# A change to a kernel

A Trainium2 kernel in Tile. Each change is traced through the code before it is run; then its result is given, and at the end why.

## The inputs

From the reference program:

~~~python
D_MODEL = 1024
BATCH = 1
SEQ = 1024
DEPTH = 2
GRID_W = 64
CTX_LEN = 256
N_MIXERS = 2
N_A = (DEPTH + N_MIXERS - 1) // N_MIXERS
N_B = DEPTH // N_MIXERS
LAST_CTX_READER = (DEPTH - 1) - ((DEPTH - 1) % N_MIXERS)
ALPHA = (2 * DEPTH) ** 0.25
BETA = (8 * DEPTH) ** -0.25
GLA_HEADS = 4
GLA_DK = D_MODEL // 2
GLA_DV = D_MODEL
GLA_DK_HEAD = GLA_DK // GLA_HEADS
GLA_DV_HEAD = GLA_DV // GLA_HEADS
GLA_RANK = 16
GLA_GATE_NORM = 16.0
GLA_CHUNK = GRID_W
GLA_Q_SCALE = GLA_DK_HEAD ** -0.5
GLA_CTX_COLS = GLA_DK + GLA_DV + 2 * GLA_RANK
GLA_IN = GLA_CTX_COLS + GLA_DK + GLA_DV
GM_WIDTH = 3 * D_MODEL
GM_GROUPS = 4
GM_CHUNK = 128
GM_ROWS_PER_CHUNK = GM_CHUNK // GRID_W
FFN_HIDDEN = -(-8 * D_MODEL // (3 * 256)) * 256
kernel_name = 'hybrid_gla_gmlp_prefix_dit'
_drawn_inputs = setup_inputs
def setup_inputs(seed: int = 0) -> dict:
    key = jax.random.key(seed)
    ks = jax.random.split(key, 24)
    D = D_MODEL
    def nrm(k, shape, s):
        return jax.random.normal(k, shape, jnp.float32) * s
    return {
        'x': nrm(ks[0], (BATCH, SEQ, D), 1.0),
        'c': nrm(ks[1], (BATCH, D), 1.0),
        'ctx': nrm(ks[2], (BATCH, CTX_LEN, D), 1.0),
        'c_ctx': nrm(ks[3], (D,), 1.0),
        'mod_w': nrm(ks[4], (DEPTH, D, 6 * D), 0.5 * D ** -0.5),
        'mod_b': nrm(ks[5], (DEPTH, 6 * D), 0.02),
        'ln_g': 1.0 + nrm(ks[6], (DEPTH, 2, D), 0.02),
        'ln_b': nrm(ks[7], (DEPTH, 2, D), 0.02),
        'gla_w_in': nrm(ks[8], (N_A, D, GLA_IN), D ** -0.5),
        'gla_w_decay': nrm(ks[9], (N_A, 2, GLA_RANK, GLA_DK), GLA_RANK ** -0.5),
        'gla_b_decay': 1.0 + nrm(ks[10], (N_A, 2, GLA_DK), 0.1),
        'gla_norm_g': 1.0 + nrm(ks[11], (N_A, GLA_DV_HEAD), 0.02),
        'gla_w_out': nrm(ks[12], (N_A, GLA_DV, D), BETA * GLA_DV ** -0.5),
        'gm_w_in': nrm(ks[13], (N_B, D, 2 * GM_WIDTH), D ** -0.5),
        'gm_ln_g': 1.0 + nrm(ks[14], (N_B, GM_WIDTH), 0.02),
        'gm_ln_b': nrm(ks[15], (N_B, GM_WIDTH), 0.02),
        'gm_w_s': nrm(ks[16], (N_B, GM_GROUPS, GM_CHUNK, GM_CHUNK), GM_CHUNK ** -0.5),
        'gm_b_s': 1.0 + nrm(ks[17], (N_B, GM_CHUNK, GM_GROUPS), 0.02),
        'gm_w_out': nrm(ks[18], (N_B, GM_WIDTH, D), BETA * GM_WIDTH ** -0.5),
        'ffn_w_gate': nrm(ks[19], (DEPTH, D, FFN_HIDDEN), D ** -0.5),
        'ffn_w_up': nrm(ks[20], (DEPTH, D, FFN_HIDDEN), D ** -0.5),
        'ffn_w_down': nrm(ks[21], (DEPTH, FFN_HIDDEN, D), BETA * FFN_HIDDEN ** -0.5),
    }
def setup_inputs(seed=0):
    import zlib
    import numpy as np
    out = dict(_drawn_inputs(seed))
    spreads = {}
    factors = {'ctx': 6.738,
     'c_ctx': 8.0,
     'mod_b': 4.215,
     'gla_w_decay': 4.64,
     'gla_b_decay': 8.0,
     'gla_norm_g': 39.487,
     'gm_ln_g': 47.88,
     'gm_ln_b': 50.073,
     'gm_b_s': 51.106}
    for name, (base, spread) in spreads.items():
        noise = np.random.default_rng([zlib.crc32(name.encode()), seed]).standard_normal(out[name].shape)
        drawn = base * np.exp(spread * noise) if base else spread * noise
        out[name] = __import__('jax').numpy.asarray(drawn.astype(out[name].dtype))
    for name, factor in factors.items():
        out[name] = (out[name] * factor).astype(out[name].dtype)
    return out
~~~

## The kernel

This version passes the check below. Parts that the changes do not touch are left out, as marked.

~~~python
import math
from contextlib import ExitStack
import concourse.bass as bass
import concourse.tile as tile
from concourse import mybir
from concourse._compat import with_exitstack
F32 = mybir.dt.float32
F32R = mybir.dt.float32r
U32 = mybir.dt.uint32
NOSYNC = mybir.DependencyInfo(mybir.DependencyClass.NoSync, mybir.DependencyReason.DATA)
AF = mybir.ActivationFunctionType
ALU = mybir.AluOpType
P = 128
D = 1024
NF = D // P
T = 1024
NT = T // P
LC = 256
NH = 4
DKH = 128
DVH = 256
RANK = 16
GATE_NORM = 16.0
CTX_COLS = 512 + 1024 + 32
HID = 2816
NHID = HID // P
GMW = 3072
NGM = GMW // P
GMG = 4
DEPTH = 2
ALPHA = (2 * DEPTH) ** 0.25
Q_SCALE = DKH ** -0.5
LN_EPS = 1e-5
RMS_EPS = 1e-6
FB = 6
NV = (3, 7)
FS = 2
FR = 10
BG = 2
EARLY = 4
# ... lines 41 to 47 stand in the diff
AHEAD = 17
LEAD = 3
LEADV = 2
# ... lines 51 to 57 stand in the diff
    tc: tile.TileContext,
    x, c, ctx_in, c_ctx, mod_w, mod_b, ln_g, ln_b,
    gla_w_in, gla_w_decay, gla_b_decay, gla_norm_g, gla_w_out,
    gm_w_in, gm_ln_g, gm_ln_b, gm_w_s, gm_b_s, gm_w_out,
    ffn_w_gate, ffn_w_up, ffn_w_down,
    cst, tri, msk,
    out,
):
    nc = tc.nc
    V = nc.vector
    S = nc.scalar
    G = nc.gpsimd
    PSUM = bass.MemoryType.PSUM
    DRAM = bass.MemoryType.DRAM
    cp = ctx.enter_context(tc.tile_pool(name="cp", bufs=1))
    rp = ctx.enter_context(tc.tile_pool(name="rp", bufs=6))
    wp = ctx.enter_context(tc.tile_pool(name="wp", bufs=6))
    zp = ctx.enter_context(tc.tile_pool(name="zp", bufs=33))
    sp = ctx.enter_context(tc.tile_pool(name="sp", bufs=8))
    kp = ctx.enter_context(tc.tile_pool(name="kp", bufs=7))
    tpool = ctx.enter_context(tc.tile_pool(name="tp", bufs=10))
    pm = ctx.enter_context(tc.tile_pool(name="pm", bufs=4, space=PSUM))
    pa = ctx.enter_context(tc.tile_pool(name="pa", bufs=4, space=PSUM))
    dr = ctx.enter_context(tc.tile_pool(name="dr", bufs=1, space=DRAM))
    cnt = [0]
    def nm(s):
        cnt[0] += 1
        return f"{s}_{cnt[0]}"
    def R(shape=(P, D), dt=F32):
        return rp.tile(list(shape), dt, tag="r", name=nm("raw"))
    def W(shape, dt=F32R):
        return wp.tile(list(shape), dt, tag="w", name=nm("w"))
    def Z(shape=(P, D), dt=F32, name="z"):
        return zp.tile(list(shape), dt, tag="z", name=nm(name))
    def SS(shape=(P, 512), dt=F32, name="s"):
        return sp.tile(list(shape), dt, tag="s", name=nm(name))
    def KK(shape=(P, P), dt=F32, name="k"):
        return kp.tile(list(shape), dt, tag="k", name=nm(name))
    def TT(n=8, name="t"):
        return tpool.tile([P, n], F32, tag="t", name=nm(name))
    def PM(shape=(P, 512)):
        return pm.tile(list(shape), F32, tag="pm", name=nm("pm"))
    def PA(shape=(P, 512)):
        return pa.tile(list(shape), F32, tag="pa", name=nm("pa"))
    def f32(ap):
        return ap.bitcast(F32)
    def sub_lo(lo, src, hi):
        V.tensor_tensor(out=lo, in0=src, in1=f32(hi), op=ALU.subtract)
    def mm3(ps, lhs, rhs, first, last):
        nc.tensor.matmul(ps, lhsT=lhs[0], rhs=rhs[0], start=first, stop=False)
        nc.tensor.matmul(ps, lhsT=lhs[0], rhs=rhs[1], start=False, stop=False)
        nc.tensor.matmul(ps, lhsT=lhs[1], rhs=rhs[0], start=False, stop=last)
    def mmf(ps, lhsT, rhs, first=True, last=True):
        nc.tensor.matmul(ps, lhsT=lhsT, rhs=rhs, start=first, stop=last)
# ... lines 112 to 126 left out
    ps = PA()
# ... lines 128 to 132 left out
    V.tensor_scalar(norm_col, norm_col, -0.5, None, op0=ALU.mult)
    def ada_acc(i, n):
        acc = Z(name="ada")
        brow = R()
        nc.sync.dma_start(brow[0:1, :], mod_b[i:i + 1, n * D:(n + 1) * D])
        for kt in range(NF):
            sc = cols0[:, 2 * kt:2 * kt + 1]
            raw = R()
            nc.sync.dma_start(raw, mod_w[i, kt * P:(kt + 1) * P, n * D:(n + 1) * D])
            if kt == 0:
                V.tensor_scalar(acc, raw, sc, None, op0=ALU.mult)
                V.tensor_tensor(out=acc[0:1, :], in0=acc[0:1, :], in1=brow[0:1, :], op=ALU.add)
            else:
                V.scalar_tensor_tensor(acc, raw, sc, acc, op0=ALU.mult, op1=ALU.add)
            if kt < NF - 1:
                yield
        return acc
    box = {}
    pending = []
    def background(steps):
        for _ in range(steps):
            if not pending:
                return
            try:
                next(pending[0])
            except StopIteration:
                pending.pop(0)
    def ada_col(acc, dst):
        ps = PA()
        for f in range(NF):
            mmf(ps[:, f:f + 1], acc[:, f * P:(f + 1) * P], ones[:, 0:1])
        V.tensor_copy(dst, ps[:, 0:NF])
    def ada_row(key, i, n):
        acc = yield from ada_acc(i, n)
        d = dr.tile([1, D], F32, name="row_" + key)
        for hh in range(2):
            sl = slice(hh * 512, (hh + 1) * 512)
            ps = PA()
            mmf(ps, ones, acc[:, sl])
            row = SS(name="grow")
            S.copy(row[0:1, :], ps[0:1, :])
            nc.sync.dma_start(d[:, sl], row[0:1, :])
        box[key] = d[0, :]
# ... lines 176 to 178 left out
    def next_cols(key, i, s, li, n_sh, n_sc):
        Sc, Bc = col_tile("S" + key), col_tile("B" + key)
# ... lines 181 to 183 left out
        V.tensor_scalar(Sc, Sc, 1.0, None, op0=ALU.add)
        t = TT(name="lb")
        o = 48 + (i * 2 + s) * 8
        V.tensor_tensor(out=t[:, 0:NF], in0=cols1[:, o:o + 8], in1=Sc, op=ALU.mult)
        V.tensor_tensor(out=Bc, in0=Bc, in1=t[:, 0:NF], op=ALU.add)
        V.scalar_tensor_tensor(Sc, Sc, -0.5, cols1[:, 32 + o:40 + o], op0=ALU.mult, op1=ALU.mult)
        box[key] = (Sc, Bc)
# ... lines 191 to 193 left out
    for n in range(2):
        rows, sums = PM(), Z((P, 2, 512), name="ada")
        for kt in range(NF):
            raw = R()
            nc.sync.dma_start(raw, mod_w[0, kt * P:(kt + 1) * P, n * D:(n + 1) * D])
            mmf(rows[0:2, :], cols0[:, 2 * kt:2 * kt + 2], raw[:, 0:512], kt == 0, kt == NF - 1)
            for cond in range(2):
                sc = cols0[:, 2 * kt + cond:2 * kt + cond + 1]
                if kt == 0:
                    V.tensor_scalar(sums[:, cond, :], raw[:, 512:1024], sc, None, op0=ALU.mult)
                else:
                    V.scalar_tensor_tensor(sums[:, cond, :], raw[:, 512:1024], sc, sums[:, cond, :],
                                           op0=ALU.mult, op1=ALU.add)
        mrow = SS(name="mrow")
        S.copy(mrow[0:2, :], rows[0:2, :])
        ps = PA((P, NF, 2))
# ... lines 210 to 213 left out
        for cond in range(2):
            V.tensor_tensor(out=(B0, S0)[n][cond], in0=ps[:, :, cond], in1=cols0[:, 18 + n * 8:26 + n * 8], op=ALU.add)
            if n == 1:
                V.tensor_scalar(S0[cond], S0[cond], 1.0, None, op0=ALU.add)
# ... lines 218 to 223 left out
    ps = PA()
    nc.tensor.transpose(ps[:, 0:112], vec1[0:112, :], ident[0:112, 0:112])
    V.tensor_copy(cols1, ps[:, 0:112])
    def new_a(half):
        return [[Z((P, 2, 512), F32R, "a") for _ in range(4)] for _ in range(2)]
    def make_a(src, Sc, Bc, dst, n):
        w = n * P
        for f in range(NF):
            ps = PA((P, w))
            for t in range(n):
                nc.tensor.transpose(ps[:, t * P:(t + 1) * P], src[t][:, f * P:(f + 1) * P], ident)
            av = SS((P, w), name="av")
            S.activation(av, ps, AF.Identity, scale=Sc[:, f:f + 1], bias=Bc[:, f:f + 1])
            hi, lo = dst(f)
            V.tensor_copy(hi, av)
            V.tensor_tensor(out=lo, in0=av, in1=f32(hi), op=ALU.subtract)
    A = [None, None]
    def a_dst(half):
        return lambda f: (A[half][0][f // 2][:, f % 2, :], A[half][1][f // 2][:, f % 2, :])
# ... lines 243 to 247 left out
    def a_dst2(tp):
        half, o = tp // 2, (tp % 2) * 256
        return lambda f: tuple(A[half][p][f // 2][:, f % 2, o:o + 256] for p in range(2))
    def load2(src, tp):
        ts = []
# ... lines 253 to 271 left out
    def w_col(w, c0):
        raw = R((P, NF, P))
        nc.sync.dma_start(raw, w[:, c0:c0 + P].rearrange("(k p) c -> p k c", p=P))
        hi, lo = W((P, NF, P)), W((P, NF, P))
# ... lines 276 to 278 left out
    def w_blk(w, c0):
        his, los = [], []
        for g in range(2):
# ... lines 282 to 284 left out
            hi, lo = W((P, 4, 256)), W((P, 4, 256))
# ... lines 286 to 290 left out
    def w_down(w, j, grow, after=None, early=False):
        raw = Z(name="wraw") if early else R()
        load = nc.sync.dma_start(raw, w[j * P:(j + 1) * P, :])
        if early:
            queue_after(load, after)
        G.tensor_tensor(out=raw, in0=raw, in1=grow, op=ALU.mult)
        hi, lo = Z(dt=F32R, name="wd"), Z(dt=F32R, name="wd") if early else W((P, D))
        queue_after(S.copy(hi, raw), after)
        sub_lo(lo, raw, hi)
        return hi, lo
    def queue_after(ins, after):
        if after is not None:
            tc.add_manual_dep(ins.ins, after.ins.name, NOSYNC, reason="slot order")
        return ins
# ... lines 305 to 331 left out
    def load_set(name, after):
        pre = S.preload_act_table_set(name)
        tc.add_manual_dep(pre.ins, after.ins.name, NOSYNC, reason="table set")
# ... lines 335 to 339 left out
    raw = R((P, NF, 32))
# ... lines 341 to 349 left out
        V.tensor_tensor(out=dst[64:96, :], in0=ps[64:96, :], in1=f32(dst[64:96, :]), op=ALU.subtract)
# ... lines 351 to 354 left out
    for half in range(2):
        ps = PM()
# ... lines 357 to 374 left out
    raw = R()
# ... lines 376 to 382 left out
    KQ = {}
    def qk_proj(c0, scale, key, half, ctile=None):
        tiles = KQ.setdefault(key, [None] * 4)
        for q in range(2):
            tiles[half * 2 + q] = Z((P, NH, 256), name=key)
        for h in range(NH):
# ... lines 389 to 391 left out
            for q in range(2):
                dst = tiles[half * 2 + q][:, h, :]
                src = ps[:, q * 256:(q + 1) * 256]
# ... lines 395 to 427 left out
    for _ in qk_proj(0, 1.0, "k", 1, kc):
        background(BG)
    ps = PM((P, LC))
    proj_col(ps, wa_v, ac_rhs)
    stack(ASC, ps, LC)
    for _ in v_proj(1, True):
        background(BG)
    def gates(d, stk, o):
        ps = PM()
# ... lines 437 to 439 left out
        after_set(S.activation(u, u, AF.Exp, scale=-1.0), expln)
        S.activation(u, u, AF.Ln, bias=1.0)
        V.scalar_tensor_tensor(u, ps, 0.0, u, op0=ALU.min, op1=ALU.subtract)
        g = Z((P, 2, 512), F32R, "g")
        S.copy(g[:, 0, :], u)
        G.tensor_tensor(out=g[:, 1, :], in0=u, in1=f32(g[:, 0, :]), op=ALU.subtract)
        return g
    def cums(ps, g, h, tmat):
        nc.tensor.matmul(ps, lhsT=g[:, 0, h * P:(h + 1) * P], rhs=tmat, start=True, stop=False)
        nc.tensor.matmul(ps, lhsT=g[:, 1, h * P:(h + 1) * P], rhs=tmat, start=False, stop=True)
# ... lines 450 to 469 left out
    def chain(steps):
        def decay(s):
            s["g"] = gates(s["d"], s["stk"], s["o"])
        def keys(s):
            tmat, s["e0"], s["dl"] = ((TFK, 2, 1), (TBK, 0, 128))[s["d"]]
            E = s["E"] = Z((P, 4, 256), name="E")
            for hp in range(2):
# ... lines 477 to 479 left out
                hs = slice(hp * 2, hp * 2 + 2)
# ... lines 481 to 491 left out
        def state(s):
            old, new, E = s["old"](), Z((P, NH, 256), name="S"), s["E"]
# ... lines 494 to 515 left out
        V.tensor_scalar(v, ss, scale, eps, op0=ALU.mult, op1=ALU.add)
# ... lines 517 to 529 left out
        V.scalar_tensor_tensor(y, w, 3.0, y, op0=ALU.subtract, op1=ALU.mult)
# ... lines 531 to 541 left out
    def stage1(n):
# ... lines 543 to 548 left out
        E = W((P, 8, P), F32)
# ... lines 550 to 555 left out
        V.tensor_tensor(out=Q[:, 1:4:2, :], in0=E[:, 1:4:2, :], in1=kh.to_broadcast([P, 2, P]), op=ALU.mult)
        V.tensor_tensor(out=Q[:, 4:6, :], in0=E[:, 4:6, :], in1=qh.to_broadcast([P, 2, P]), op=ALU.mult)
        G.tensor_tensor(out=Q[:, 6:7, :], in0=E[:, 6:7, :], in1=kh, op=ALU.mult)
# ... lines 559 to 567 left out
        V.tensor_tensor(out=X, in0=px[:, 0, :], in1=diag2, op=ALU.mult)
# ... lines 569 to 593 left out
        S.activation(junk, oh, AF.Square, accum_out=tk["ssq"][:, h:h + 1])
# ... lines 595 to 600 left out
    def row_tile(src, scale, after=None):
        row = Z(name="row")
        if scale == 1.0:
            queue_after(nc.sync.dma_start(row, src.partition_broadcast(P)), after)
            return row
        raw = R()
        nc.sync.dma_start(raw, src.partition_broadcast(P))
        queue_after(S.activation(row, raw, AF.Copy, scale=scale), after)
        return row
    def og_weights(fs, early=False):
        return [w_down(gla_w_out[0], f, box["g1t"], None, early) for f in fs]
    def og_lhs(fs, hl):
        for f in fs:
            hl.append([Z((P, T), F32R, "ogT") for _ in range(2)])
        for half in range(2):
            for f, h in zip(fs, hl):
# ... lines 617 to 619 left out
                sl = slice(half * 512, (half + 1) * 512)
# ... lines 621 to 624 left out
    def og_ops(fs):
        hl = []
        wds = box["wd0"] if fs[0] == 0 else og_weights(fs)
# ... lines 628 to 638 left out
                og["first"], og["steps"] = og_ops(OGB[0])
# ... lines 640 to 656 left out
    slots = chain(steps)
    fwd = forward()
    done, item = 0, 0
    for work in (qk_proj(CTX_COLS, Q_SCALE, "q", 1), qk_proj(0, 1.0, "k", 0), v_proj(0, False),
                 qk_proj(CTX_COLS, Q_SCALE, "q", 0)):
        for _ in work:
# ... lines 663 to 673 left out
    for _ in fwd:
        pass
    DT0, DT1, MT = PM, PA, PA
    def down_tok(t, lhs, wds):
        res = []
        for ch in range(2):
            ps = (DT0, DT1)[ch]()
            n = len(wds)
            for j in range(n):
                mm3(ps, lhs(j, t), [w[:, ch * 512:(ch + 1) * 512] for w in wds[j]], j == 0, j == n - 1)
            res.append(ps)
        return res
    def add_acc(acc, pss):
        for ch in range(2):
            sl = slice(ch * 512, (ch + 1) * 512)
            V.tensor_tensor(out=acc[:, sl], in0=acc[:, sl], in1=pss[ch], op=ALU.add)
    def stats_tok(acc):
        st = kp.tile([P, 2, 6], F32, tag="st", name=nm("st"))
        for ch in range(2):
            V.bn_stats(out=st[:, ch, :], in_=acc[:, ch * 512:(ch + 1) * 512])
        mv = TT(name="mv")
        V.bn_aggr(out=mv[:, 0:2], in_=st)
        return mv[:, 0:1], rstd(mv[:, 1:2], 1, 1.0, LN_EPS, True)
    TB, KR = {}, {}
    def new_op(name):
        TB[name] = [[Z((P, 2, 512), F32R, "t" + name.lower()) for _ in range(2)] for _ in range(2)]
    def turned(src, f):
        ps = MT()
        for t in range(4):
            nc.tensor.transpose(ps[:, t * P:(t + 1) * P], src[t][:, f * P:(f + 1) * P], ident)
        return ps
    def make_first(src, Sc, Bc):
        for g, name in enumerate(("B11", "B21")):
            new_op(name)
            KR[g] = [Z((P, 2, 512), F32, "kr") for _ in range(2)]
            for f in range(4):
                ff = g * 4 + f
                S.activation(KR[g][f // 2][:, f % 2, :], turned(src, ff), AF.Identity,
                             scale=Sc[:, ff:ff + 1], bias=Bc[:, ff:ff + 1])
                if f % 2:
                    hi, lo = [TB[name][p][f // 2] for p in range(2)]
                    S.copy(hi, KR[g][f // 2])
                    V.tensor_tensor(out=lo, in0=KR[g][f // 2], in1=f32(hi), op=ALU.subtract)
                    yield
    def make_second(src, Sc, Bc):
        for name in ("T1", "T2", "T3", "B22", "T4"):
            TB[name] = [[None] * 2 for _ in range(2)]
        for f in range(4):
            bs = []
            for g in range(2):
                ff = g * 4 + f
                bv = SS(name="bv")
                S.activation(bv, turned(src, ff), AF.Identity, scale=Sc[:, ff:ff + 1], bias=Bc[:, ff:ff + 1])
                bs.append(bv)
            k1, k2 = bs
            o1, o2 = [KR[g][f // 2][:, f % 2, :] for g in range(2)]
            t1, t2, t3 = [SS(name=n) for n in ("ta", "tb", "tc")]
            sub = ALU.subtract
            def split(name, v, e):
                for p in range(2):
                    if f % 2 == 0:
                        TB[name][p][f // 2] = Z((P, 2, 512), F32R, "t" + name.lower())
                hi, lo = [TB[name][p][f // 2][:, f % 2, :] for p in range(2)]
                S.copy(hi, v)
                e.tensor_tensor(out=lo, in0=v, in1=f32(hi), op=sub)
            V.tensor_tensor(out=t1, in0=k1, in1=o1, op=sub)
            V.tensor_tensor(out=t2, in0=k2, in1=t1, op=sub)
            split("T2", t2, V)
            split("T1", t1, V)
            V.tensor_tensor(out=t3, in0=k2, in1=k1, op=sub)
            V.tensor_tensor(out=t2, in0=o2, in1=t2, op=sub)
            split("T3", t3, G)
            split("B22", k2, G)
# ... lines 747 to 755 left out
    def w_ops(first, second, s3, split, lead):
        a11, a12 = first()
        sub, add = ALU.subtract, ALU.add
        yield split(a11)
        if lead:
            yield split(a12)
        a21, a22 = second()
        s3 = s3()
        G.tensor_tensor(out=s3, in0=a11, in1=a21, op=sub)
        V.tensor_tensor(out=a21, in0=a21, in1=a22, op=add)
        V.tensor_tensor(out=a11, in0=a21, in1=a11, op=sub)
        yield split(a11)
        yield split(a21)
        if not lead:
            yield split(a12)
        G.tensor_tensor(out=a12, in0=a12, in1=a11, op=sub)
        yield split(s3)
        yield split(a12)
        yield split(a22)
    slow = []
    def hp():
        return tc.high_priority(30)
    def step():
        if slow:
            slow[0] -= 1
            if slow[0] < 0:
                slow[0] = slow[2] - 1
                if next(slow[1], 1) == 1:
                    slow.clear()
    def run_units(units, lead):
        gens = [u[0](True) for u in units[:lead]] or [units[0][0](False)]
        rs, xss = [{} for _ in units], [{} for _ in units]
        def prod(n, p, op):
            _, product, acc_of, _ = units[n]
            xs, r = xss[n], rs[n]
            new = p[2] not in xs
            if new:
                xs[p[2]] = acc_of(p[2])
            product(xs[p[2]], op, p[1], new)
            step()
            def piece(k):
                r[k] = [SS(name=k) for _ in xs[p[2]]]
                return zip(r[k], xs[p[2]])
            with hp():
                if p is P1:
                    for d, q in piece("p1"):
                        box["p1"] = S.copy(d, q)
                elif p is P6 or p is P7:
                    for (d, q), b in zip(piece("u2" if p is P6 else "u3"), r["p1"]):
                        V.tensor_tensor(out=d, in0=b, in1=q, op=ALU.add)
                elif p is P5:
                    for d, q in piece("e"):
                        S.copy(d, q)
        ops = [next(g) for g in gens]
        yield
        if lead:
            nxt = []
            for n in range(lead):
                prod(n, P1, ops[n])
                nxt.append(next(gens[n]))
            for n in range(lead):
                prod(n, P2, nxt[n])
            ops = []
            yield
        gen = gens[0]
        for n, (_, _, _, use) in enumerate(units):
            follow = None
            if n + 1 < len(units):
                follow = gens[n + 1] if n + 1 < lead else units[n + 1][0](False)
            new = []
            prods = REST if n < lead else PROD
            while len(ops) < len(prods):
                ops.append(next(gen))
            for m, p in enumerate(prods):
                prod(n, p, ops[m])
                if follow is not None and (n + 1 >= lead or m < 5):
                    new.append(next(follow))
            ops, gen = new, follow
            use(xss[n], rs[n])
            yield
    def unit_col(w, c0, use):
        def operands(lead):
            raws = []
            def load():
                for g in range(2):
                    raw = R((P, 4, 256))
                    nc.sync.dma_start(
                        raw, w[g * 512:(g + 1) * 512, c0:c0 + 256].rearrange("(k p) c -> p k c", p=P))
                    raws.append(raw)
                return [raw[:, :, 0:P] for raw in raws]
            return w_ops(load, lambda: [raw[:, :, P:256] for raw in raws], lambda: SS((P, 4, P), name="s3"),
                         split, lead)
        def split(src):
            op = W((P, 2, 4, P))
            S.copy(op[:, 0], src)
            sub_lo(op[:, 1], src, op[:, 0])
            return op
        def product(ps, op, i, first):
            for kt in range(4):
                for n, (a, b) in enumerate(((0, 0), (0, 1), (1, 0))):
                    nc.tensor.matmul(ps[0], lhsT=op[:, a, kt, :], rhs=t_op(i, kt, b),
                                     start=first and kt == 0 and n == 0, stop=kt == 3 and n == 2,
                                     skip_group_check=True)
        return operands, product, lambda x: [(PM, PM, PA)[x]()], use
    def half(t, w):
        return t[:, w * 512:(w + 1) * 512]
    def act_blocks(func, ga, gb, xs, r):
        S.activation(half(ga, 0), xs[0][0], func)
        V.tensor_tensor(out=half(gb, 0), in0=r["p1"][0], in1=xs[1][0], op=ALU.add)
        last = G.tensor_tensor(out=half(gb, 1), in0=r["u3"][0], in1=r["e"][0], op=ALU.add)
        V.tensor_tensor(out=half(ga, 1), in0=r["u2"][0], in1=xs[2][0], op=ALU.add)
        S.activation(half(ga, 1), half(ga, 1), func)
        S.activation(gb, gb, func)
        return last
    def mul_blocks(ga, gb, xs, r):
        def mul(e, dst, in1):
            e.tensor_tensor(out=dst, in0=dst, in1=in1, op=ALU.mult)
        mul(V, half(ga, 0), xs[0][0])
        for k, x, g, w in (("p1", 1, gb, 0), ("u2", 2, ga, 1)):
            t = r[k][0]
            V.tensor_tensor(out=t, in0=t, in1=xs[x][0], op=ALU.add)
            mul(V, half(g, w), t)
# ... lines 878 to 886 stand in the diff
            mean, y = stats_tok(a)
            if t in NV:
                V.tensor_scalar(a, a, mean, y, op0=ALU.subtract, op1=ALU.mult)
                return
            my = TT(name="my")[:, 0:1]
            V.scalar_tensor_tensor(my, mean, -1.0, y, op0=ALU.mult, op1=ALU.mult)
            S.activation(a, a, AF.Identity, scale=y, bias=my)
        def finish(half):
            ts = range(half * 4, half * 4 + 4)
            yield from (make_first, make_second)[half]([acc[t] for t in ts], *box[key])
            for t in ts:
                nc.sync.dma_start(xn_d[t * P:(t + 1) * P, :], acc[t])
        return norm, finish
    def finish_out(after):
        grow, brow = row_tile(ln_g[1, 1], -0.5, after), row_tile(ln_b[1, 1], 1.0, after)
        def norm(a, t):
            mean, y = stats_tok(a)
            cuts = 2 if t == NT - 1 else 1
            for n in range(cuts):
                w = D // cuts
                sl = slice(n * w, (n + 1) * w)
                V.scalar_tensor_tensor(a[:, sl], a[:, sl], mean, grow[:, sl], op0=ALU.subtract, op1=ALU.mult)
                V.scalar_tensor_tensor(a[:, sl], a[:, sl], y, brow[:, sl], op0=ALU.mult, op1=ALU.add)
                nc.sync.dma_start(out[0, t * P:(t + 1) * P, sl], a[:, sl])
        return norm, lambda half: iter(())
    def last_block(run, js, finish, units):
        run(js, range(4), True)
        first = finish(0)
        for n, t in enumerate(range(4, NT)):
            next(first, None)
            if n == 0:
                next(units, None)
            run(js, [t], True)
        for _ in first:
            pass
        second = finish(1)
        slow.extend([DELAY, second, GAP])
        next(units, None)
        slow.clear()
        for _ in second:
            pass
        for _ in units:
            pass
    def residual(i, s, xn_d):
        def start(after):
            grow = row_tile(ln_g[i, s], -0.5 * ALPHA, after)
            for t in range(NT):
                acc[t] = Z(name="acc")
                queue_after(nc.sync.dma_start(acc[t], xn_d[t * P:(t + 1) * P, :]), after)
                V.tensor_tensor(out=acc[t], in0=acc[t], in1=grow, op=ALU.mult)
# ... lines 937 to 988 stand in the diff
        lhs, wds, first = ops
        for t in ts:
            pss = down_tok(t, lhs, wds)
            if first:
                xt = R()
                nc.sync.dma_start(xt, x[0, t * P:(t + 1) * P, :])
                acc[t] = Z(name="acc")
                for ch in range(2):
                    sl = slice(ch * 512, (ch + 1) * 512)
                    V.scalar_tensor_tensor(acc[t][:, sl], xt[:, sl], ALPHA, pss[ch], op0=ALU.mult, op1=ALU.add)
            else:
                add_acc(acc[t], pss)
            if last:
                norm(acc[t], t)
    def ffn_units(i, h_d, steps):
        tiles = {}
        def gate(u):
            def use(xs, r):
                tiles[u] = [Z(name="gate"), Z(name="gate")]
                box["last"] = act_blocks(AF.Silu, *tiles[u], xs, r)
            return unit_col(ffn_w_gate[i], u * 256, use)
# ... lines 1010 to 1024 stand in the diff
        pass
    op = og["first"]
    for fs in OGB[1:]:
        nxt, steps = og_ops(fs)
        for t in range(NT):
            og_run(op, [t])
            for _ in range(2 * (t + 1) * len(fs) // NT - 2 * t * len(fs) // NT):
                next(steps)
        op = nxt
    pending += later[EARLY:]
    last_block(og_run, op, finish, ffn_units(0, h0_d, FBG))
# ... lines 1036 to 1042 stand in the diff
        def load(g, o):
            raw = R((P, 4, 256))
            nc.sync.dma_start(raw, w[g * 512:(g + 1) * 512, c0 + o:c0 + o + 256].rearrange("(k p) c -> p k c", p=P))
            return raw
        def operands(lead):
            return w_ops(lambda: [load(0, 0), load(1, 0)], lambda: [load(0, 256), load(1, 256)],
                         lambda: Z((P, 4, 256), name="s3"), split, lead)
        def split(src):
            hi, lo = W((P, 4, 256)), W((P, 4, 256))
            S.copy(hi, src)
            sub_lo(lo, src, hi)
            return hi, lo
        def product(ps, op, i, first):
            for h in range(2):
                for q in range(2):
                    o, t = ps[h][:, q * 256:(q + 1) * 256], h * 2 + q
                    for kt in range(4):
                        for n, (a, b) in enumerate(((0, 0), (0, 1), (1, 0))):
                            nc.tensor.matmul(o, lhsT=t_op(i, kt, b)[:, t * P:(t + 1) * P], rhs=op[a][:, kt, :],
                                             start=first and q == 0 and kt == 0 and n == 0, stop=kt == 3 and n == 2,
                                             skip_group_check=True)
        def use(xs, r):
            for n in range(2):
                for w_ in range(2):
                    vt = Z((P, 2, 2, 256), name="gv")
                    q3 = lambda t: t.rearrange("p (s c) -> p s c", s=2)
                    if w_ == 0:
                        S.activation(vt[:, :, 0, :], q3(xs[0][n]), AF.Gelu)
                        V.tensor_tensor(out=vt[:, :, 1, :], in0=q3(r["p1"][n]), in1=q3(xs[1][n]), op=ALU.add)
                        S.activation(vt[:, :, 1, :], vt[:, :, 1, :], AF.Gelu)
                    else:
                        V.tensor_tensor(out=vt[:, :, 0, :], in0=q3(r["u2"][n]), in1=q3(xs[2][n]), op=ALU.add)
                        G.tensor_tensor(out=vt[:, :, 1, :], in0=q3(r["u3"][n]), in1=q3(r["e"][n]), op=ALU.add)
# ... lines 1076 to 1079 left out
                    nc.sync.dma_start(
                        gv_d[t0 * P:(t0 + 2) * P, c0 - GMW:c0 - GMW + 512].rearrange("(q p) c -> p q c", p=P),
# ... lines 1082 to 1085 left out
        x1 = PA if vb == 0 else PM
        return operands, product, lambda x: [(PM, x1, PA)[x]() for _ in range(2)], use
    mv = cp.tile([P, NT, 2], F32, name="gmv")
    gr = cp.tile([P, 2, NT], F32, name="grs")
    bs_col = cp.tile([P, GMG], F32, name="bs_col")
    nc.sync.dma_start(bs_col, gm_b_s[0])
    per_g = NGM // GMG
    gm, vhs = {}, {}
    def v_stats():
        for t in range(NT):
            V.bn_aggr(out=mv[:, t, :], in_=gst[:, t])
        V.tensor_scalar(gr[:, 0, :], rstd(mv[:, :, 1], NT, 1.0, LN_EPS, True), -0.5, None, op0=ALU.mult)
        V.scalar_tensor_tensor(gr[:, 1, :], mv[:, :, 0], -1.0, gr[:, 0, :], op0=ALU.mult, op1=ALU.mult)
    def spatial_load(g):
        raw = gm[g] = KK(name="gw")
        nc.sync.dma_start(raw, gm_w_s[0, g])
    def spatial_turn(g):
        ps = PA((P, P))
# ... lines 1104 to 1106 left out
        V.tensor_scalar(dg, ident, bs_col[:, g:g + 1], None, op0=ALU.mult)
        gm[g] = [wT, dg]
    def spatial_rows(g):
        wT, dg = gm[g]
        ps = PA((P, 2, P))
        mmf(ps[:, 0, :], ones, wT)
        mmf(ps[:, 1, :], ones, dg)
        rows = [KK(name="rows") for _ in range(2)]
        for q in range(2):
            V.tensor_copy(rows[q], ps[:, q, :])
        gm[g] = [wT] + rows
    def v_load(ct):
        vh = vhs[ct] = Z((P, NT, P))
        nc.sync.dma_start(vh, gv_d[:, ct * P:(ct + 1) * P].rearrange("(t p) c -> p t c", p=P))
    def v_norm(ct):
        vh = vhs[ct]
        for t in range(NT):
            S.activation(vh[:, t, :], vh[:, t, :], AF.Identity, scale=gr[:, 0, t:t + 1], bias=gr[:, 1, t:t + 1])
    def ready(u, g):
        if g is not None:
            spatial_turn(g)
        v_norm(2 * u)
        yield
        if g is not None:
# ... lines 1131 to 1139 stand in the diff
        bias = KK(name="bias")
        V.scalar_tensor_tensor(bias, rs, cols1[:, 24 + ct:25 + ct], rb,
                               op0=ALU.mult, op1=ALU.add)
        for half in range(2):
            pv = PA((P, 4, P))
            for q in range(4):
                mmf(pv[:, q, :], vh[:, half * 4 + q, :], wT)
            s = SS((P, 4, P), name="sv")
            V.scalar_tensor_tensor(s, pv, cols1[:, ct:ct + 1],
                                   bias.unsqueeze(1).to_broadcast([P, 4, P]), op0=ALU.mult, op1=ALU.add)
            sl = slice(half * 512, (half + 1) * 512)
            G.tensor_tensor(out=gu[:, sl], in0=gu[:, sl], in1=s.rearrange("p a c -> p (a c)"), op=ALU.mult)
    def v_next(u):
        if u == GMW // 256:
            return
        g = 2 * u // per_g if u == 0 else (2 * u + 2) // per_g
        g = g if g not in gm and g < GMG else None
        v_load(2 * u)
        v_load(2 * u + 1)
        if g is not None:
            spatial_load(g)
        slow.extend([VDEL, ready(u, g), 2])
    def unit_u(u):
        def use(xs, r):
            ga, gb = Z(name="gu"), Z(name="gu")
# ... lines 1165 to 1178 stand in the diff
        'gla_b_decay', 'gla_norm_g', 'gla_w_out', 'gm_w_in', 'gm_ln_g', 'gm_ln_b', 'gm_w_s', 'gm_b_s',
        'gm_w_out', 'ffn_w_gate', 'ffn_w_up', 'ffn_w_down']
_OUTS = [((1, T, D), 'float32')]
def _consts():
    import numpy as np
    i = np.arange(P)
    eye = np.eye(P, dtype=np.float32)
    cst = np.concatenate([eye, 1.0 + eye, np.ones((P, P), np.float32)], 1).astype(np.float32)
    j, k = i[:, None], i[None, :]
    m = P // 2
    def f(a):
        return a.astype(np.float32) / np.float32(GATE_NORM)
    t1f, t4f = f(j <= k), f(j > k)
    t2f = t1f - f(j <= m - 1)
    t1b, t4b = f(j >= k), f(j < k)
    t2b = t1b - f(j >= m)
    tri = np.concatenate([t2f, -t2f, t1f, t4f, t4b, t1b, t2b, -t2b], 1).astype(np.float32)
    msk = (j > k).astype(np.uint32)
    return {"cst": cst, "tri": tri, "msk": msk}
def kernel(**inputs):
# ... lines 1199 to 1207 left out
    for name, a in given.items():
        a = _np.ascontiguousarray(a)
        arrays[f"in_{name}_dram"] = a
        args.append(nc.dram_tensor(f"in_{name}_dram", a.shape, _mybir.dt.from_np(a.dtype), kind="ExternalInput").ap())
    for i, (shape, dtype) in enumerate(_OUTS):
        dt = _mybir.dt.from_np(_np.dtype(dtype))
        args.append(nc.dram_tensor(f"out_{i}_dram", shape, dt, kind="ExternalOutput").ap())
# ... lines 1215 to 1218 left out
~~~

## The check

Each version is built for the chip and then run in the instruction-level simulator with its race detector on. The run must end, and the outputs must be finite and agree with the reference within bounds. A version can fail by a data race, a semaphore race, a deadlock, NaN or inf, wrong values, a read of memory that it has not written, or a refusal by the build. The simulator fills memory that was never written with NaN and refuses most reads of bytes that still belong to an earlier tile. Tile gives a tile its slot at its first write; tiles of one tag take their slots in the order in which the code first writes them, while other ready work may be reordered; a deadlock over slots is found when the kernel is built. The race detector takes semaphore waits and drains, with what follows from them, as order. Queue order serves between TensorE's matmuls and transposes, except in the row-tile case below; on another engine it does not order a compute instruction's write after an earlier compute instruction's read, whatever the distance. It also counts as data races, when nothing orders them, two engines on one PSUM bank and 32-partition quadrant, reads included; two matmuls from different row tiles of one tiling mode into one bank and quadrant; and two Pool instructions in which different Q7 cores both read or both write the same 16 partitions, the cores being counted from each operand's start partition. A wait on an engine's compute instruction covers its earlier compute instructions. Most reads of SBUF or PSUM bytes last written under another tensor's name are refused, padding included.

## Change 1, to the kernel above

~~~diff
--- before.py
+++ after.py
@@ -41,7 +41,6 @@
 BGR = 2
 FBG = 2
 VDEL = 2
-OPEN = 1
 LATE = 2
 LATES = (2, 0)
 LEADF = 2
@@ -51,7 +50,8 @@
 GAP = 1
 DELAY = 2
 OGB = [[0, 1], [2, 3], [4, 5, 6, 7]]
-SIZES = {"g2": [3] * 5 + [2, 5], "g3": [3] * 5 + [2, 2, 5], "g4": [3] * 5 + [2, 5]}
+TAIL = 3
+AHD = 2
 @with_exitstack
 def backbone(
     ctx: ExitStack,
@@ -878,9 +878,19 @@
         t = r["u3"][0]
         G.tensor_tensor(out=t, in0=t, in1=r["e"][0], op=ALU.add)
         mul(G, half(gb, 1), t)
-    def store_rows(dst, c0, ga, gb):
-        nc.sync.dma_start(dst[c0:c0 + P, :], ga)
-        nc.sync.dma_start(dst[c0 + P:c0 + 2 * P, :], gb)
+    def store_hidden(dst, u, ga, gb):
+        (a11, a21), (a12, a22) = [[half(t, w) for w in range(2)] for t in (ga, gb)]
+        s3, z = SS(name="hs3"), Z(name="hs")
+        s2, s4 = half(z, 0), half(z, 1)
+        rows = dst[u * P:(u + 1) * P]
+        nc.sync.dma_start(rows[:, 2:4].rearrange("p a c -> p (a c)"), gb)
+        G.tensor_tensor(out=s3, in0=a11, in1=a21, op=ALU.subtract)
+        nc.sync.dma_start(rows[:, 6], s3)
+        G.tensor_tensor(out=a21, in0=a21, in1=a22, op=ALU.add)
+        nc.sync.dma_start(rows[:, 0:2].rearrange("p a c -> p (a c)"), ga)
+        V.tensor_tensor(out=s2, in0=a21, in1=a11, op=ALU.subtract)
+        V.tensor_tensor(out=s4, in0=a12, in1=s2, op=ALU.subtract)
+        nc.sync.dma_start(rows[:, 4:6].rearrange("p a c -> p (a c)"), z)
     acc = [None] * NT
     def finish_next(i, s, key, xn_d, after):
         def norm(a, t):
@@ -937,52 +947,163 @@
             brow = row_tile(ln_b[i, s], ALPHA, after)
             return lambda t: G.tensor_tensor(out=acc[t], in0=acc[t], in1=brow, op=ALU.add)
         return start
-    def out_product(n, hidden, w_out, gate, fin, after, start, units):
-        grow, wds = box.pop("opened", None) or (row_tile(box[gate], 1.0, after), {})
-        hT = {}
-        def prep(js):
-            for j in js:
-                if j not in wds:
-                    wds[j] = w_down(w_out, j, grow, after=after)
-                hT[j] = hidden(j, after, js is blocks[-1])
-        def run(js, ts, last=False):
-            def lhs(jj, t):
-                r = hT[js[jj]]
-                if len(r) == 2:
-                    return [r[p][:, t * P:(t + 1) * P] for p in range(2)]
-                return [r[2][t // 4][:, p, t % 4 * P:(t % 4 + 1) * P] for p in range(2)]
-            for t in ts:
-                add_acc(acc[t], down_tok(t, lhs, [wds[j] for j in js]))
-                if last:
-                    norm(acc[t], t)
-        sizes = SIZES[gate]
-        blocks = [list(range(sum(sizes[:b]), sum(sizes[:b + 1]))) for b in range(len(sizes))]
-        prep(blocks[0])
+    def out_product(n, h_d, w_out, gate, fin, after, start, units):
+        sub, add, mul = ALU.subtract, ALU.add, ALU.mult
+        nd = (n + 1) // 2
+        raw, box2 = {}, {}
+        def pairs(d):
+            return min(2, n - 2 * d)
+        def w_load(k, c, d):
+            m = pairs(d)
+            t = raw[k, c, d] = Z((P, 2, 512), name="wq")
+            src = w_out[d * 512:d * 512 + m * 256, c * 512:(c + 1) * 512]
+            queue_after(nc.sync.dma_start(t[:, 0:m], src.rearrange("(s h p) c -> h p s c", h=2, p=P)[k]), after)
+        def get(k, c, d):
+            return raw[k, c, d][:, 0:pairs(d)]
+        def comb(e, k, c, a, b, op, d):
+            e.tensor_tensor(out=get(k, c, d), in0=get(*a, d), in1=get(*b, d), op=op)
+        def right(p, d):
+            if p == 1:
+                w_load(0, 0, d)
+                return get(0, 0, d)
+            if p == 2:
+                w_load(1, 0, d)
+                return get(1, 0, d)
+            if p == 5:
+                w_load(0, 1, d)
+                comb(G, 0, 0, (0, 1), (0, 0), sub, d)
+                return get(0, 0, d)
+            if p == 6:
+                w_load(1, 1, d)
+                comb(G, 0, 0, (1, 1), (0, 0), sub, d)
+                return get(0, 0, d)
+            if p == 3:
+                return get(1, 1, d)
+            if p == 7:
+                return get(0, 1, d)
+            return get(1, 0, d)
+        def behind(p, d):
+            if p == 6:
+                comb(G, 1, 0, (1, 0), (0, 0), sub, d)
+            if p == 3:
+                comb(G, 0, 1, (1, 1), (0, 1), sub, d)
+        LEFT = {1: 0, 2: 2, 5: 1, 6: 4, 3: 5, 7: 6, 4: 3}
+        def prep(p, d):
+            m = pairs(d)
+            tail = p == 4 and d >= nd - TAIL
+            lo_a = R((P, 2, 512), F32R)
+            av = lo_a[:, 0:m]
+            src = h_d[d * 256:d * 256 + m * P, LEFT[p]].rearrange("(s p) c -> p s c", p=P)
+            nc.sync.dma_start(f32(av), src)
+            hi_a = (Z if tail else W)((P, 2, 512), F32R)
+            S.copy(hi_a[:, 0:m], f32(av))
+            V.tensor_tensor(out=av, in0=f32(av), in1=f32(hi_a[:, 0:m]), op=sub)
+            bv = right(p, d)
+            hi_b, lo_b = W((P, 2, 512), F32R), (Z if tail else W)((P, 2, 512), F32R)
+            S.copy(hi_b[:, 0:m], bv)
+            sub_lo(lo_b[:, 0:m], bv, hi_b[:, 0:m])
+            behind(p, d)
+            return (hi_a, lo_a), (hi_b, lo_b)
+        todo = [(p, d) for p in (1, 2, 5, 6, 3, 7, 4) for d in range(nd)]
+        ops = []
+        def operands(k):
+            while len(ops) <= min(k + AHD, len(todo) - 1):
+                ops.append(prep(*todo[len(ops)]))
+            return ops[k]
+        def tile_mm(ps, op, d, t, first):
+            (ha, la), (hb, lb) = op
+            m = pairs(d)
+            for s in range(m):
+                c = slice(t * P, (t + 1) * P)
+                for i, (a, b) in enumerate(((ha, hb), (ha, lb), (la, hb))):
+                    nc.tensor.matmul(ps, lhsT=a[:, s, c], rhs=b[:, s, :], start=first and s == 0 and i == 0,
+                                     stop=s == m - 1 and i == 2, skip_group_check=True)
+        banks = {}
+        def product(p, x, among=None, done=None, tail=0):
+            new = x not in banks
+            if new:
+                banks[x] = [(PM, PM, PA)[x]() for _ in range(4)]
+            k0 = todo.index((p, 0))
+            for d in range(nd - tail):
+                op = operands(k0 + d)
+                for t in range(4):
+                    tile_mm(banks[x][t], op, d, t, new and d == 0)
+                    if d == nd - 1:
+                        done(t, banks[x][t])
+                if among is not None:
+                    next(among, None)
+            if tail:
+                last = [operands(k0 + d) for d in range(nd - tail, nd)]
+                for t in range(4):
+                    for d, op in zip(range(nd - tail, nd), last):
+                        tile_mm(banks[x][t], op, d, t, False)
+                    done(t, banks[x][t])
+        grow = row_tile(box[gate], 1.0, after)
+        g1, g2 = half(grow, 0), half(grow, 1)
+        pz = [Z((P, 2, 512), name="p1") for _ in range(2)]
+        p1 = [pz[t // 2][:, t % 2, :] for t in range(4)]
+        w, u2 = {}, {}
+        def add_to(e, t, c, v):
+            a = half(acc[t], c)
+            e.tensor_tensor(out=a, in0=a, in1=v, op=add)
+        def tt(e, o, a, b, op):
+            e.tensor_tensor(out=o, in0=a, in1=b, op=op)
+        def done1(t, ps):
+            queue_after(S.copy(p1[t], ps), after)
+        def done2(t, ps):
+            c = SS(name="c11")
+            tt(V, c, ps, g1, mul)
+            add_to(G, t, 0, c)
+        def done5(t, ps):
+            w[t] = SS(name="w")
+            tt(V, w[t], p1[t], ps, add)
+        def done6(t, ps):
+            if t % 2 == 0:
+                u2[t] = Z((P, 2, 512), name="u2")
+                u2[t + 1] = u2[t][:, 1, :]
+                u2[t] = u2[t][:, 0, :]
+            tt(V, u2[t], p1[t], ps, add)
+        def done3(t, ps):
+            tt(V, u2[t], u2[t], ps, add)
+            tt(V, u2[t], u2[t], g2, mul)
+            add_to(V, t, 1, u2[t])
+            norm(acc[t], t)
+            c = SS(name="c21")
+            tt(G, c, p1[t], g1, mul)
+            add_to(G, 4 + t, 0, c)
+        def done7(t, ps):
+            tt(V, w[t], w[t], ps, add)
+            tt(G, w[t], w[t], g2, mul)
+            add_to(G, 4 + t, 1, w[t])
+        def done4(t, ps):
+            c = SS(name="c21")
+            tt(V, c, ps, g1, mul)
+            add_to(V, 4 + t, 0, c)
+            norm(acc[4 + t], 4 + t)
+        product(1, 0, done=done1)
         offset = start(after)
         norm, finish = fin(after)
-        for b in range(len(blocks) - 1):
-            prep(blocks[b + 1])
-            run(blocks[b], range(NT))
-            if b < 2:
-                for t in range(b * 4, b * 4 + 4):
-                    offset(t)
-        last_block(run, blocks[-1], finish, units)
-    def loaded(src):
-        def hidden(j, after, apart):
-            raw = R()
-            nc.sync.dma_start(raw, src[j * P:(j + 1) * P, :])
-            if apart:
-                hs = [Z((P, 2, 512), F32R, "hT") for _ in range(2)]
-                for h in range(2):
-                    sl = raw[:, h * 512:(h + 1) * 512]
-                    queue_after(S.copy(hs[h][:, 0], sl), after)
-                    sub_lo(hs[h][:, 1], sl, hs[h][:, 0])
-                return None, None, hs
-            hi, lo = [Z((P, T), F32R, "hT") for _ in range(2)]
-            queue_after(S.copy(hi, raw), after)
-            sub_lo(lo, raw, hi)
-            return hi, lo
-        return hidden
+        product(2, 0, done=done2)
+        banks.pop(0)
+        for t in range(NT):
+            offset(t)
+        product(5, 2, done=done5)
+        product(6, 1, done=done6)
+        product(3, 2, done=done3)
+        first = finish(0)
+        product(7, 1, first, done7)
+        for _ in first:
+            pass
+        next(units, None)
+        product(4, 1, None, done4, TAIL)
+        second = finish(1)
+        slow.extend([DELAY, second, GAP])
+        next(units, None)
+        slow.clear()
+        for _ in second:
+            pass
+        for _ in units:
+            pass
     xn1 = dr.tile([T, D], F32, name="xn1")
     norm, finish = finish_next(0, 0, "SB1", xn1, box["F"])
     def og_run(ops, ts, last=False):
@@ -1010,15 +1131,15 @@
         def up(u):
             def use(xs, r):
                 mul_blocks(*tiles[u], xs, r)
-                store_rows(h_d, u * 256, *tiles[u])
+                store_hidden(h_d, u, *tiles[u])
                 background(steps)
             return unit_col(ffn_w_up[i], u * 256, use)
         return run_units([k(u) for u in range(HID // 256) for k in (gate, up)], LEAD)
     def ffn_down(i, h_d, key, ln, xn_d, fin, units):
-        out_product(NHID, loaded(h_d), ffn_w_down[i], key, fin, box["last"],
+        out_product(NHID // 2, h_d, ffn_w_down[i], key, fin, box["p1"],
                     residual(*ln, xn_d), units)
-    h0_d = dr.tile([HID, T], F32, name="h0_d")
-    h1_d = dr.tile([HID, T], F32, name="h1_d")
+    h0_d = dr.tile([HID // 2, 7, 512], F32, name="h0_d")
+    h1_d = dr.tile([HID // 2, 7, 512], F32, name="h1_d")
     xn2 = dr.tile([T, D], F32, name="xn2")
     xn3 = dr.tile([T, D], F32, name="xn3")
     for _ in og["steps"]:
@@ -1036,7 +1157,7 @@
     background(99)
     gw_in = gm_w_in[0]
     gv_d = dr.tile([T, GMW], F32, name="gv_d")
-    gu_d = dr.tile([GMW, T], F32, name="gu_d")
+    gu_d = dr.tile([GMW // 2, 7, 512], F32, name="gu_d")
     NVB = GMW // 512
     gst = cp.tile([P, NT, NVB, 6], F32, name="gst")
     def unit_tok(w, c0, vb):
@@ -1131,9 +1252,6 @@
             spatial_rows(g)
         v_norm(2 * u + 1)
         yield
-        if u == GMW // 256 - 1:
-            grow = row_tile(box["g3"], 1.0)
-            box["opened"] = grow, {j: w_down(gm_w_out[0], j, grow) for j in range(OPEN)}
     def v_mix(ct, gu):
         wT, rs, rb = gm[ct // per_g]
         vh = vhs.pop(ct)
@@ -1165,14 +1283,14 @@
             box["last"] = act_blocks(AF.Gelu, ga, gb, xs, r)
             v_mix(2 * u, ga)
             v_mix(2 * u + 1, gb)
-            store_rows(gu_d, u * 256, ga, gb)
+            store_hidden(gu_d, u, ga, gb)
             v_next(u + 1)
         return unit_col(gw_in, u * 256, use)
     def gm_units():
         return run_units([unit_tok(gw_in, GMW + vb * 512, vb) for vb in range(NVB)]
                          + [unit_u(u) for u in range(GMW // 256)], LEADV)
     ffn_down(0, h0_d, "g2", (0, 0), xn1, lambda after: finish_next(0, 1, "SB2", xn2, after), gm_units())
-    out_product(NGM, loaded(gu_d), gm_w_out[0], "g3", lambda after: finish_next(1, 0, "SB3", xn3, after),
+    out_product(NGM // 2, gu_d, gm_w_out[0], "g3", lambda after: finish_next(1, 0, "SB3", xn3, after),
                 box["p1"], residual(0, 1, xn2), ffn_units(1, h1_d, 0))
     ffn_down(1, h1_d, "g4", (1, 0), xn3, finish_out, iter(()))
 _INS = ['x', 'c', 'ctx', 'c_ctx', 'mod_w', 'mod_b', 'ln_g', 'ln_b', 'gla_w_in', 'gla_w_decay',
~~~

### Trace

1. The hunks.
 - Constants: `OPEN` and `SIZES` go; `TAIL = 3` and `AHD = 2` come.
 - `store_rows` becomes `store_hidden`, which stores seven [128,512] blocks per unit (tags s and z).
 - `out_product` is rewritten as a seven-product scheme (tags r, w, z, s; PSUM tags pm and pa). `loaded` goes.
 - `up` and `unit_u` call `store_hidden`.
 - `h0_d`, `h1_d` and `gu_d` take shape [n*128, 7, 512]. `ffn_down` passes `NHID // 2` and `box["p1"]`.
 - The `opened` prefetch in `ready` goes. The gMLP call passes `NGM // 2`.

2. Block contents in `store_hidden`. `a11, a21` are the halves of `ga` and `a12, a22` those of `gb`. Columns 2:4 take `gb` (a12, a22), column 6 takes a11-a21, and then `a21 += a22`. Columns 0:2 take a11 and S1, and 4:6 take S2 = S1-a11 and S4 = a12-S2. `LEFT = {1: 0, 2: 2, 5: 1, 6: 4, 3: 5, 7: 6, 4: 3}` picks A11, A12, S1, S2, S4, S3, A22, and all seven columns are written. s3 reads a21 before the in-place add, an order Tile tracks. This closes.

3. Right operands. p=5 gives T1 = B12-B11 in (0,0). p=6 gives T2 = B22-T1, then `behind` makes (1,0) = B21-T2, used by p=4. p=3 uses B22, then (0,1) becomes B22-B12 for p=7. Does the output sum come out?
 - Bank set 0 holds P1+P2 = C11.
 - `done3` has P1+P6+P5+P3 = C12.
 - `done7` has P1+P5+P6+P7 = C22.
 - `done4` adds P6+P7+P4, with `p1[t]*g1` added in `done3`: C21.
 The algebra is right.

4. Shapes. n = 11 gives nd = 6, with pairs = 2,2,2,2,2,1; the last `src` covers rows 2560 to 2816 = HID. n = 12 gives six full pairs, ending at 3072. Every read is cut with `0:m`, so no unwritten part is read. In `product(4, ..., TAIL)` the first loop runs d = 0..2, so `d == nd - 1` is never met there, and `done` is called only in the tail. No fault.

5. PSUM slots. `banks[x] = [(PM, PM, PA)[x]() for _ in range(4)]`. Set 0 takes all four pm slots for products 1 and 2. Set 1 takes all four pm slots from product 6 until `done4`, serving products 6, 7 and 4. Set 2 takes the four pa slots for products 5 and 3. `finish(0)` uses `MT = PA` only after product 3, when set 2 has its last readers. So these four products' sets fit, but no other pm tile can be written between product 6 and `done4`.

6. z slots, 33. The wq tiles peak near 19 (6 of (1,0), 6 of (0,1), and (0,0) giving way to (1,1)). Around product 6's end there are 18 wq, 8 acc, 1 grow, 2 p1 and 2 u2, which is 31, and 33 with `finish_out`'s two rows. Tight, with no excess found at that point.

7. w slots, 6, in steady state. `operands(k)` prepares up to k+2 before op k's matmuls are traced. A normal op writes three w tiles: hi_a, hi_b, lo_b. Do three ops, nine tiles, lock? Op k+2's tiles wait for op k's matmuls, which need only op k's tiles and the banks. No cycle; the third op simply waits.

8. The `next(units, None)` between product 7 and product 4. Product 7 has k0 = 30; its last trip is `operands(35)`, which prepares through index 37 = (4,1). Then the units' first step runs, and only then does product 4 call `operands(36)`, which prepares index 38 = (4,2). Which slots does that step take and hold?
 In the first call, `ffn_down(0, ...)`, units is `gm_units()` with `LEADV = 2`. `ops = [next(g) for g in gens]` runs two `w_ops` to the first `yield split(a11)`. Each loads `load(0, 0), load(1, 0)`: two r tiles. Each splits with `hi, lo = W((P, 4, 256)), W((P, 4, 256))`: two w tiles. Together that is four r and four w.

9. When are those four w tiles released? Their readers are the matmuls of `prod(n, P1, ops[n])`, traced at the second `next(units, None)`, after product 4. P1 must lie in accumulator 0, since `use` applies Gelu straight to `xs[0][n]` as the finished first block; the P1 tuple itself is in lines left out. `lambda x: [(PM, x1, PA)[x]() for _ in range(2)]` makes accumulator 0 a pm tile. By step 5 all four pm slots belong to `banks[1]` until `done4`.

10. Now op (4,2). `tail = p == 4 and d >= nd - TAIL` is 2 >= 3, false, so it needs three w tiles. Order of first writes under tag w: (4,0) three, (4,1) three, units four, (4,2) three. Once (4,0) and (4,1) are consumed, six slots are free. The units take four, hi_a and hi_b of (4,2) take the last two, and lo_b gets none.
 Can any of the six come free? hi_a is read by `(ha, lb)`, which needs lo_b. hi_b is read by the later `(la, hb)` of the same accumulating bank, behind it. The unit tiles wait for pm, pm waits for `done4`, `done4` waits for the matmuls of (4,2), and those wait for lo_b. The circle is closed, and 4 + 3 = 7 against `bufs=6`.

11. Might the scheduler escape by giving lo_b its slot before the units? Tiles of one tag are first written in code order, and the units come first in the code. No escape.

12. The r tag checks this separately. The four unit raws are still needed by later `w_ops` steps (`a11` and `a12` are read again for the sums), whose splits need w tiles behind (4,2). The tail holds three lo_a tiles at once, because `last` keeps (4,3), (4,4) and (4,5) through every t: 4 + 3 = 7 against six. The tail's three hi_b against the units' four w tiles gives seven as well.

13. The second call has `ffn_units` with `LEAD = 3`: three units load two r tiles each, filling all six, and lo_a of (4,2) then has none. Those raws are read until `split(a21)` and the a12 subtraction, whose w tiles come after hi_a of (4,2), and hi_a needs lo_a. It locks too. The third call has `iter(())` and is free of this.

14. The replaced `last_block` path also advanced the units early, but every `prep` of the last block had already been traced, so nothing behind the units competed for r or w. The new code puts op preparation after them.

15. Other places. The DMA into `f32(av)`, then `S.copy`, then the in-place VectorE subtraction is ordered by Tile. GpSimd operands in `comb`, `add_to` and `done7` are all SBUF, as the Trainium skill's PSUM page requires, since GpSimd cannot touch PSUM; PSUM reads are by VectorE and ScalarE. VectorE instructions such as `tt(V, w[t], p1[t], ps, add)` have one PSUM input, within that page's limit of one. Nothing earlier refuses the build.

16. Weighing. The algebra, shapes and bank plan hold. The slot cycle at (4,2) in the first `ffn_down` follows from fixed counts and code order, so it does not depend on the schedule, and it should be met while the kernel is built, before any value exists. The forecast is a deadlock over the w slots, with the r slots as a second cause.

Verdict before the run: it deadlocks (chance of passing: 5 in 100).

### Result

The version deadlocked.

~~~text
DeadlockException: Deadlock detected!
Tile pm_2023_11406 (needed by I-11408, InstMatmult from kernel.py::1182) is waiting for a slot of tag 'pm' of pool 'pm' (bufs=4); all of that tag's slots are held by pm_1843_10388, pm_1844_10389, pm_1845_10390, pm_1846_10391.
Tile raw_1988_11230 (needed by I-11231, InstDMACopy from kernel.py::997) is waiting for a slot of tag 'r' of pool 'rp' (bufs=6); all of that tag's slots are held by raw_1972_11148, raw_1973_11150, raw_1976_11156, raw_1977_11158, raw_1980_11164, raw_1984_11197.
Tile w_1983_11170 (needed by I-11172, InstTensorTensor from kernel.py::105) is waiting for a slot of tag 'w' of pool 'wp' (bufs=6); all of that tag's slots are held by w_1974_11152, w_1975_11153, w_1978_11160, w_1979_11161, w_1981_11166, w_1982_11169.
If the tiles on a line above must be live at the same time, raise bufs= for their tag or give some of them another tag.
  line 1333, in kernel: with _tile.TileContext(nc) as tc:
~~~

## Trying a fix

Steps 8 to 10 found it: four unit tiles (`w_1974`, `w_1975`, `w_1978`, `w_1979`) plus (4,2)'s `w_1981`, `w_1982` fill `w`, so its `lo_b`, `w_1983`, waits; `pm_1843` to `pm_1846` stay held. Product 4's preparation must precede the units, as step 14 implies; this keeps their early start.

~~~diff
--- before.py
+++ after.py
@@ -1095,4 +1095,5 @@
         for _ in first:
             pass
+        operands(len(todo) - 1)
         next(units, None)
         product(4, 1, None, done4, TAIL)
~~~

All tiles of product 4 now get their `w` and `r` slots before the units' tiles, and they free without the units, so both lead counts are served. The three tail operands need six `z` tiles beside accumulators, `kr` and first-half operands, near 33, but remaining weight tiles free on the way. The later calls and the numerical bounds have not been run yet and remain the main risk. Chance of passing: 83 in 100.

The patched version passed the check.

The run confirms that with product 4's preparation traced ahead of the units, the whole kernel builds and agrees with the reference in the simulator, the later calls included; it was not run on a chip. It does not prove the `z` estimate near 33. The patch cures the fault and keeps the units' early start, giving up only the lookahead limit `AHD` for product 4.

## Why change 1 failed

The check's own rule decides it: tiles of one tag are first written in code order, so an operand prepared later cannot pass the units' tiles, even when their readers wait for its product. Before the change, `prep(blocks[b + 1])` had listed the whole last block before `last_block` advanced the units, so the units' tiles could wait but block none of its operands.

On a chip. The build stops while the instructions are being ordered, so no program exists and nothing reaches a chip.

The trace in hindsight. Steps 8 to 11 decided it, and they hold. Step 9 rested on left-out lines for the P1 tuple; the pm wait in the message settles that the waiting product's tile is in pm.

Step 13 is false in "Those raws are read until `split(a21)` and the a12 subtraction": `a12` and `a22` lie in the second raw, which is read until the final `yield split(a22)`. Its conclusion for the second call, six unit raws against `bufs=6`, stands but was not run with the fault in place. The patched version locks neither there nor at the r and w counts of step 12: the counts are the same, but with all operands first only the units' tiles wait.

Step 5 miscounts in "these four products' sets": three bank sets serve the seven products. Its slot plan is right.

To carry over. When the next phase's generator starts before the current phase has prepared all its operands, list the first writes of each shared tag in code order, count them against `bufs`, and check that no operand still to be prepared is left without a slot by tiles that can free only after that operand is used.
